# A change to a kernel

A Trainium2 kernel in raw Bass. Each change is traced through the code before it is run; then its result is given, and at the end why.

## The inputs

From the reference program:

~~~python
D_MODEL = 1024
BATCH = 1
SEQ = 256
DEPTH = 2
CHUNK = 64
N_MIXERS = 2
N_A_LAYERS = (DEPTH + 1) // 2
N_B_LAYERS = DEPTH // 2
EPS = 1e-6
RET_HEADS = 4
RET_QK_DIM = D_MODEL // RET_HEADS
RET_V_DIM = 2 * RET_QK_DIM
RET_V_WIDTH = RET_HEADS * RET_V_DIM
RET_IN_WIDTH = 2 * D_MODEL + 2 * RET_V_WIDTH
ROPE_BASE = 10000.0
SGU_BLOCK = 128
SGU_GROUPS = 8
SGU_FFN = 6 * D_MODEL
SGU_HALF = SGU_FFN // 2
SGU_GROUP_DIM = SGU_HALF // SGU_GROUPS
PEER_HEADS = 8
PEER_NKEYS = 128
PEER_EXPERTS = PEER_NKEYS * PEER_NKEYS
PEER_KEY_DIM = 256
PEER_HALF = PEER_KEY_DIM // 2
PEER_TOPK = 16
PEER_TOKEN_BLOCK = 128
DEPTH_2 = 1
MEM_LEN = 256
ATT_WIDTH = D_MODEL // 2
HEAD_DIM = 64
N_ATT_HEADS = ATT_WIDTH // HEAD_DIM
CONV_WIDTH = D_MODEL - ATT_WIDTH
CONV_K = 3
DILATED_PATTERNS = ((128, 1), (512, 4), (2048, 16))
N_MEM_HEADS = 4
MEM_HEAD_DIM = D_MODEL // N_MEM_HEADS
D_FF = 4 * D_MODEL
NORM_EPS = 1e-6
NEG_INF = -1e30
IN_COLS = 3 * ATT_WIDTH + 3 * CONV_WIDTH
def setup_inputs(seed=0):
    out = dict(first_inputs(seed))
    for name, value in second_inputs(seed + 1).items():
        if name != "x":
            out[name + "_2"] = value
    return out
def setup_inputs(seed=0):
    import zlib
    import numpy as np
    out = dict(_drawn_inputs(seed))
    spreads = {}
    factors = {'sgu_b_in': 4.619,
     'sgu_ln_g': 4.043,
     'sgu_ln_b': 7.774,
     'g_mix_2': 3.757,
     'g_attn_out_2': 8.0,
     'g_conv_out_2': 8.0,
     'g_xattn_2': 8.0,
     'g_mem_2': 8.0,
     'g_mlp_2': 4.993,
     'g_final_2': 2.736}
    for name, (base, spread) in spreads.items():
        noise = np.random.default_rng([zlib.crc32(name.encode()), seed]).standard_normal(out[name].shape)
        drawn = base * np.exp(spread * noise) if base else spread * noise
        out[name] = __import__('jax').numpy.asarray(drawn.astype(out[name].dtype))
    for name, factor in factors.items():
        out[name] = (out[name] * factor).astype(out[name].dtype)
    return out
~~~

## The kernel

This version passes the check below. Parts that the changes do not touch are left out, as marked.

~~~python
import collections
from contextlib import ExitStack
import numpy as np
import concourse.bass as bass
from concourse import mybir
F32 = mybir.dt.float32
F32R = mybir.dt.float32r
BF16 = mybir.dt.bfloat16
I32 = mybir.dt.int32
U32 = mybir.dt.uint32
ALU = mybir.AluOpType
ACT = mybir.ActivationFunctionType
AX_X = mybir.AxisListType.X
P = 128
D = 1024
S = 256
TT = S // P
KD = D // P
# ... lines 19 to 37 left out
R = 4
RH = 4
BN = 512
BK = 4
# ... lines 42 to 46 left out
ATT_PAIRS = 4
# ... lines 48 to 83 left out
    at, before, held = [], [], {}
# ... lines 85 to 102 left out
    place, before, held = [], [], {}
# ... lines 104 to 114 left out
def numbered(names):
    return {name: i for i, name in enumerate(names)}
def sums_in_order():
    out = [("ret_in", c) for c in range(11)] + [("ret_y", 0), ("ret_y", 1), ("ret_in", 11), ("ret_y", 2), ("ret_y", 3)] + [("ret_out", c) for c in range(2)]
# ... lines 119 to 125 stand in the diff
    return numbered(out)
def small_in_order():
    def turned(n):
        return [("hT", n, t, g) for t, g in (sorted(ALL, key=lambda p: p[1]) if n in BY_HALVES else ALL)]
    def mods(*vs):
        return [("mod", v, half) for v in vs for half in range(2)]
    out = turned(0) + [("first_mod", v) for v in range(2)] + [("ret_s", h) for h in range(RET_HEADS)] + mods(4) + [("ygT", b) for b in range(8)] + mods(5, 6)
    for l in range(2):
        hT = turned(1 + 2 * l)
        out += hT
        out += [("scores", l, c, t) for c in range(4) for t in range(TT)] + mods(7 + 4 * l)
        if l == 1:
            out += turned(6)
        if l == 0:
            out += mods(2, 3) + turned(2) + mods(8, 9)
# ... lines 141 to 147 stand in the diff
    out += turned(8)
    return numbered(out)
def two_blocks(nc, w, out):
    MATS = matrices(w)
    blocks, first_block_of = [], {}
    for name, ap, kt, ns in MATS:
        inner = len(ns) if name == ("w_out",) else 1
# ... lines 155 to 157 left out
        for n, kb in sorted(places, key=lambda place: place[1]) if inner > 1 else places:
            blocks.append(ap[n, kb].rearrange("p (k n) -> p k n", k=BK))
    SUM = sums_in_order()
    SMALL = small_in_order()
    pair_of = {name: i % 3 for name, i in SUM.items()}
# ... lines 163 to 168 stand in the diff
    ends_sum, mat_ends = {}, {}
    for (name, _, kt, ns) in MATS:
        for n in ns:
            label = name + (n - 6 if name == ("sgu_v",) else n,)
            last = block_of(name, n, kt // BK - 1)
            ends_sum[last] = ("kv", n + 1) if name == ("mem_kv",) else ("sum", SUM[label] + 1)
# ... lines 175 to 192 left out
    with ExitStack() as ctx:
# ... lines 194 to 200 left out
        ring = sb("ring", [P, R, BK, BN])
# ... lines 202 to 211 left out
        ident = sb("ident", [P, P])
        ones = sb("ones", [P, P])
# ... lines 214 to 224 left out
        def at(name, offset, *shape, dt=F32):
            assert offset + int(np.prod(shape)) <= ARENA, name
            return nc.alloc_sbuf_tensor_at(name, [P, *shape], dt, offset=arena_base + 4 * offset)[:]
        hT_high, hT_low = at("hT_high", 0, KD, S, dt=F32R), at("hT_low", 2048, KD, S, dt=F32R)
        hT = (hT_high, hT_low)
# ... lines 230 to 267 left out
        m_h = nc.alloc_sbuf_tensor_at("m_h", [P, TT, D], F32, offset=mod_base)[:]
        m_kT = nc.alloc_sbuf_tensor_at("m_kT", [P, KD, S], F32, offset=mod_base + 8192)[:]
        m_v = nc.alloc_sbuf_tensor_at("m_v", [P, TT, D], F32, offset=mod_base)[:]
# ... lines 271 to 277 stand in the diff
        b_att, b_mask, b_stat = at("b_att", 18696, TT, 512), at("b_mask", 21256, 384), at("b_stat", 22408, 2, 4, 4)
        b_rs, b_ga, b_cvn = at("b_rs", 20488, S), at("b_ga", 20744, 512), b_sq
        b_tap = b_qT
# ... lines 281 to 285 left out
        final_gain, mix_gain, x_gain, f_gain, out_gain = gain[:, 0, :], mod[:, 1, 1, :], gain[:, 1, :], gain[:, 0, :], gain[:, 1, :]
        pair = [ctx.enter_context(nc.psum_tensor(f"pair{i}", [P, 2, 512], F32)) for i in range(3)]
        small = [ctx.enter_context(nc.psum_tensor(f"small{i}", [P, 512], F32)) for i in range(2)]
        w_in = [sem(f"w_in{i}") for i in range(R + 2)]
# ... lines 290 to 292 left out
        sum_ready = sem("sum_ready")
        sum_taken = [sem(f"sum_taken{i}") for i in range(3)]
        small_ready = sem("small_ready")
# ... lines 296 to 327 left out
        sq_ready, cms_ready, croot_ready, mcv_ready = sem("sq_ready"), sem("cms_ready"), sem("croot_ready"), sem("mcv_ready")
        smax_ready, e_ready, p_ready = sem("smax_ready"), sem("e_ready"), sem("p_ready")
        arow_ready = sem("arow_ready")
        relu_ready, a_ready, a_low = sem("relu_ready"), sem("a_ready"), sem("a_low")
        out_ready, out_done = sem("out_ready"), sem("out_done")
        dve_step, act_step, pool_step = sem("dve_step"), sem("act_step"), sem("pool_step")
# ... lines 334 to 336 left out
            def did(ins, signal=step, value=None):
                if signal is step:
                    count[0] += 1
                    value = count[0]
                ins.then_inc(signal, 1)
                pending[signal.name] = (signal, value)
            def settle():
                for signal, value in pending.values():
                    eng.wait_ge(signal, value)
                pending.clear()
            return did, settle
        def wait_block_free(eng, old):
            if old in ends_sum:
                which, value = ends_sum[old]
                eng.wait_ge(kv_ready if which == "kv" else sum_ready, value)
            else:
                eng.wait_ge(w_used, old + 1 - sum(e <= old for e in ends_sum))
        def block_after(mat, n):
            return min(mat_ends[mat + (n,)][0] + 2, limit - 1)
        def taken_sum(name):
            return sum_taken[pair_of[name]], pair_uses[name] + 1
# ... lines 358 to 360 left out
        def sum_of(name):
            return pair[pair_of[name]]
        def small_of(name):
            return small[SMALL[name] % 2]
# ... lines 365 to 381 left out
        for after, count in zip((25, 25, 26, 27, 28, 29), RET_LATER):
# ... lines 383 to 422 left out
        def _(sp):
            sp.dma_start(col[:], w["cols"]).then_inc(c_in, 16)
            for k in range(KD):
                sp.dma_start(first_rows[k].rearrange("p a d -> p (a d)"), w["ada_w"][0, k * P:(k + 1) * P, 0:2 * D]).then_inc(first_in[k], 16)
                if k == 1:
                    sp.dma_start(x[:], w["x"][0].rearrange("(t p) d -> p t d", p=P)).then_inc(x_in, 16)
                    sp.dma_start(ident[:], w["ident"]).then_inc(cst_in, 16)
            for i in range(limit):
                if raw_before[i] is not None:
                    wait_block_free(sp, raw_before[i])
                if i in early:
                    l = query_first.index(i - 4 - early[i] + R)
                    if early[i] == R:
                        sp.wait_ge(sum_ready, SUM[("sgu_out", 1) if l else ("ret_out", 1)] + 1)
# ... lines 437 to 440 left out
                sp.dma_start(raws[raw_at[i]], blocks[i]).then_inc(w_in[raw_at[i]], 16)
# ... lines 442 to 450 left out
        def _(pool):
            def load_gain(dst, row, signal):
                pool.dma_start(dst, bc(row.rearrange("(a d) -> a d", a=1), [P, D])).then_inc(signal, 16)
            def gathers(l):
                for s in range(TT * PICKS):
# ... lines 456 to 459 left out
                    if s == OPEN_AT:
                        pool.wait_ge(small_ready, SMALL[("scores", l, 3, TT - 1)] + 1)
# ... lines 462 to 470 left out
                    if s == 6:
                        pool.wait_ge(sum_ready, SUM[("query", l, 1)] + 1)
# ... lines 473 to 478 left out
            def lows(blocks_here):
                for i in blocks_here:
                    pool.wait_ge(w_high, i + 1)
                    nc.gpsimd.tensor_tensor(raw_lows[raw_at[i]], raws[raw_at[i]], ring_high[:, high_at[i]].bitcast(F32), ALU.subtract)\
                        .then_inc(w_low_pool, 1)
            def convolution():
                G = nc.gpsimd
                did, settle = own(pool, pool_step)
                pool.wait_ge(conv_in_ready, 1)
                for q in range(4):
                    did(G.tensor_scalar(b_cv[:, q, :], b_uT[:, q, 0:S], col[:, 36 + q:37 + q], None, ALU.mult))
                settle()
                for tap, product in ((1, b_sq), (2, b_tap)):
# ... lines 492 to 501 stand in the diff
                l, part = MODS[v]
                if v in gain_rows:
                    n = sorted(gain_rows).index(v)
# ... lines 505 to 539 left out
        def _(pe):
            def open_sum(name):
                if pair_uses[name]:
                    pe.wait_ge(sum_taken[pair_of[name]], pair_uses[name])
            def open_small(name):
                i = SMALL[name]
                if i >= 2:
                    pe.wait_ge(small_taken[i % 2], i // 2)
# ... lines 548 to 564 left out
            def rows_product(name, mat, n, lhs, kt, before=None, apart=0):
# ... lines 566 to 570 left out
                for step in range(len(order) - apart):
# ... lines 572 to 575 left out
                    mm.then_inc(sum_ready if step == end else w_used, 1)
                for t in range(TT if apart else 0):
                    for step in range(len(order) - apart, len(order)):
# ... lines 579 to 581 left out
                        if t == TT - 1:
                            mm.then_inc(sum_ready if step == end else w_used, 1)
                    if t == 0:
                        mm.then_inc(half_ready, 1)
            def columns_product(name, mat, n, rhs, kt=KD, before=None, parts=None, during=None, tiles=range(4)):
                parts = range(kt // BK) if parts is None else parts
                if 0 in parts and 0 in tiles:
                    open_sum(name)
                acc = sum_of(name)
                for kb in parts:
                    if before:
                        before(kb)
                    i = first_block_of[mat + (n,)] + kb
                    high, low = split(i)
                    for nt in tiles:
                        if during and kb == parts[0]:
                            during(nt)
                        for k in range(BK):
                            kk = kb * BK + k
                            n_tile = slice(nt * P, (nt + 1) * P)
                            for j, (a, b) in enumerate(((high, rhs[0]), (high, rhs[1]), (low, rhs[0]))):
                                mm = nc.tensor.matmul(acc[:, nt // 2, nt % 2 * S:(nt % 2 + 1) * S], a[:, k, n_tile], b[:, kk, :],
                                                      start=(kk == 0 and nt % 2 == 0 and j == 0), stop=(kk == kt - 1 and j == 2),
                                                      skip_group_check=True)
                    if tiles[-1] == 3:
                        mm.then_inc(sum_ready if kb == kt // BK - 1 else w_used, 1)
            def first_columns_product():
# ... lines 609 to 611 left out
                for kb in range(2):
# ... lines 613 to 628 left out
                    mm.then_inc(sum_ready if kb else w_used, 1)
            def sum_mod(v):
                pe.wait_ge(ada_used, (v - 1) * KD)
                rows = summed(v)
                for half in range(2):
                    name = ("mod", v, half)
                    open_small(name)
                    nc.tensor.matmul(small_of(name)[:, :], ones[:], rows[:, half * 512:(half + 1) * 512],
                                     start=True, stop=True).then_inc(small_ready, 1)
            def sum_first_columns(v):
# ... lines 639 to 644 left out
                mm.then_inc(small_ready, 1)
# ... lines 646 to 655 left out
            def turn_group(n, h, t, g):
# ... lines 657 to 662 left out
                mm.then_inc(small_ready, 1)
            def turn_rows(n, h, tiles=range(TT)):
                if TT - 1 in tiles:
                    keep_running(("hT", n, tiles[0], 0), FILL.get(n, 0))
# ... lines 667 to 669 left out
            def first_tile(n, name, mat, c, step):
                if step == 0:
                    open_sum(name)
                    for g in range(2):
                        pe.wait_ge(*taken_small(("hT", n, 0, g)))
                tile_product(sum_of(name), mat, c, step, step, hT, 0, step == 0, step == 1)
            def second_tile(n, name, mat, c):
                for step in range(2):
                    pe.wait_ge(*taken_small(("hT", n, 1, step)))
                    tile_product(sum_of(name), mat, c, step, step, hT, 1, step == 0, step == 1).then_inc(sum_ready if step else w_used, 1)
# ... lines 680 to 684 left out
            def parts_of_hT(n):
                def wait(kb):
                    for t in range(TT):
                        pe.wait_ge(*taken_small(("hT", n, t, kb)))
                return wait
            def wait_hT(n):
                for t in range(TT):
                    for g in range(2):
                        pe.wait_ge(*taken_small(("hT", n, t, g)))
            def retention():
# ... lines 695 to 697 left out
                def attend(h):
                    name = ("ret_s", h)
                    pe.wait_ge(*taken_sum(("ret_in", h // 2)))
                    pe.wait_ge(*taken_sum(("ret_in", 2 + h // 2)))
# ... lines 702 to 709 left out
                    mm.then_inc(small_ready, 1)
                def gather_values(h):
                    name = ("ret_y", h)
                    pe.wait_ge(scores_ready, h + 1)
                    pe.wait_ge(*taken_sum(("ret_in", 4 + h)))
# ... lines 715 to 719 left out
                    nc.tensor.matmul(acc[:, 1, :], r_sT[:, h, S:S + P], vh[:, 1, :], start=False, stop=True)\
                        .then_inc(sum_ready, 1)
                def turn_head(h):
                    pe.wait_ge(yg_ready, h + 1)
                    for b in (2 * h, 2 * h + 1):
# ... lines 725 to 729 left out
                        mm.then_inc(small_ready, 1)
# ... lines 731 to 754 left out
            def peer(l):
# ... lines 756 to 758 left out
                def first_head():
                    name = ("query", l, 1)
                    open_sum(name)
                    for kb in range(2):
                        pe.wait_ge(*taken_small(("hT", n, 0, kb)))
                        pe.wait_ge(w_in[raw_at[first + kb]], 16 * raw_count[first + kb])
# ... lines 765 to 797 left out
                def scores(c):
                    pe.wait_ge(keys_in, 16 * (l + 1))
                    pe.wait_ge(*taken_sum(("query", l, c)))
                    for t in range(TT):
# ... lines 802 to 806 left out
                        mm.then_inc(small_ready, 1)
# ... lines 808 to 810 left out
                head_scores(sum_of(("query", l, 1))[:, 1, :], 0, (0,)).then_inc(first_scores, 1)
# ... lines 812 to 817 left out
                for g in range(2):
                    pe.wait_ge(*taken_small(("hT", n, 1, g)))
                head_terms((1,), (0, 1))
                head_terms((2,), (0,)).then_inc(query_head, 1)
                head_terms((2,), (1,)).then_inc(sum_ready, 1)
                pe.wait_ge(first_copied, l + 1)
                columns_product(("query", l, 1), ("query", l), 1, hT, parts=(0,), tiles=(0,))
                pe.wait_ge(*taken_sum(("query", l, 0)))
                for t in range(TT):
                    open_small(("scores", l, 0, t))
                    head_scores(small_of(("scores", l, 0, t)), t, (0, 1) if t else (1,)).then_inc(small_ready, 1)
                columns_product(("query", l, 1), ("query", l), 1, hT, parts=(0,), tiles=(1, 2, 3))
                columns_product(("query", l, 1), ("query", l), 1, hT, parts=(1,))
                def between(s):
                    if s in PIECES:
                        piece = PIECES.index(s) + 8
                        c, kb, nt = 1 + piece // 8, piece // 4 % 2, piece % 4
# ... lines 835 to 857 left out
                            first_tile(5, ("w_in", 2), ("w_in",), 2, step)
# ... lines 859 to 861 left out
                for i in range(UNITS):
# ... lines 863 to 881 left out
                    if h == PEER_HEADS - 1:
                        pe.wait_ge(uv_used, (l * TT + t + 1) * PICKS)
                        pe.sem_inc(sum_ready, 1)
            def memory_block(c, kb):
                if c == 0 and kb == 0:
                    wait_hT(6)
                    pe.wait_ge(*taken_sum(("query", 1, 2)))
# ... lines 889 to 908 left out
            def sgu():
# ... lines 910 to 920 left out
                def mix(b):
# ... lines 922 to 929 left out
                    mm.then_inc(small_ready, 1)
# ... lines 931 to 939 left out
            def softmax_turned(tag, h, blocks_of):
# ... lines 941 to 944 left out
                mm.then_inc(small_ready, 1)
            def hybrid():
                turn_rows(5, b_h, (1,))
                second_tile(5, ("w_in", 2), ("w_in",), 2)
                def att_scores(b):
                    name = ("att", b)
                    open_sum(name)
                    for j in range(2):
                        lo = j * HD
                        for t in range(TT):
                            keys = (t + 1) * P
                            mm = nc.tensor.matmul(sum_of(name)[:, j, t * S:t * S + keys], b_qT[lo:lo + HD, b, t * P:(t + 1) * P],
                                                  b_kT[lo:lo + HD, b, 0:keys], start=True, stop=True)
                    mm.then_inc(sum_ready, 1)
                def att_turn(b):
                    pe.wait_ge(e_ready, 4 * (b + 1))
                    for j in range(2):
                        softmax_turned("att", 2 * b + j, [b_e[:, b % 2, j, q * P:(q + 1) * P] for q in range(3)])
                def att_out(b):
                    for j in range(2):
                        pe.wait_ge(*taken_small(("attT", 2 * b + j)))
                    name = ("atto", b)
                    open_small(name)
                    for j in range(2):
                        h, pT = 2 * b + j, b_pT[b % 2][:, j, :]
                        o = [small_of(name)[:, (2 * t + j) * HD:(2 * t + j + 1) * HD] for t in range(TT)]
                        vh = b_v[:, :, h * HD:(h + 1) * HD]
                        nc.tensor.matmul(o[0], pT[:, 0:P], vh[:, 0, :], start=True, stop=True)
# ... lines 973 to 1009 stand in the diff
                    return tile_product(sum_of(("w_out", c)), ("w_out",), c, kb, kb, b_mT, t, kb == 0, kb == 1)
# ... lines 1011 to 1024 stand in the diff
                        if c == 1 and t == 1:
                            for tile in range(TT):
                                turn_group(7, b_h, tile, 0)
                        mm = out_tile(c, 1, t)
                    mm.then_inc(sum_ready, 1)
            def memory():
                def scores(h):
                    name = ("matt", h)
                    open_sum(name)
                    acc = sum_of(name)
# ... lines 1035 to 1038 left out
                    mm.then_inc(sum_ready, 1)
# ... lines 1040 to 1042 left out
                def attend(h):
# ... lines 1044 to 1051 left out
                    mm.then_inc(small_ready, 1)
# ... lines 1053 to 1062 left out
                pe.wait_ge(*taken_sum(("q_mem", 0)))
# ... lines 1064 to 1068 left out
                pe.wait_ge(*taken_sum(("q_mem", 1)))
# ... lines 1070 to 1100 left out
        def _(dve):
# ... lines 1102 to 1105 left out
            def lows(upto):
                while split_blocks[0] <= upto:
                    i = split_blocks[0]
                    if i not in low_by_pool:
                        dve.wait_ge(w_high, i + 1)
                        did(V.tensor_tensor(raw_lows[raw_at[i]], raws[raw_at[i]], ring_high[:, high_at[i]].bitcast(F32), ALU.subtract),
                            w_low, low_by_dve.index(i) + 1)
                    split_blocks[0] += 1
# ... lines 1114 to 1124 left out
            def adas(count):
                for j in range(ada_done[0], ada_done[0] + count):
# ... lines 1127 to 1133 left out
                    if k == KD - 1 and v > 7:
                        dve.wait_ge(small_ready, SMALL[("mod", v - 1, 1)] + 1)
# ... lines 1136 to 1149 left out
            def scale_row(v):
                scaled[0] += 1
                dve.wait_ge(mod_gain_in, 16 * scaled[0])
                for half in range(2):
                    name, part = ("mod", v, half), slice(half * 512, (half + 1) * 512)
                    dve.wait_ge(small_ready, SMALL[name] + 1)
# ... lines 1156 to 1193 left out
            def wait_tile(name, t):
                if t == 0:
                    dve.wait_ge(half_ready, {("ret_out", 1): 1, ("sgu_out", 1): 2, ("down", 1): 3}[name])
                else:
                    dve.wait_ge(sum_ready, SUM[name] + 1)
# ... lines 1199 to 1213 left out
            def product_by_halves(n, name, g, scale):
                dve.wait_ge(sum_ready, SUM[name] + 1)
                for t in range(TT):
                    xc = x[:, t, half(g)]
                    did(V.tensor_tensor(xc, xc, sum_of(name)[:, t, :], ALU.add), *(taken_sum(name) if t else (dve_step, None)))
                    settle()
                    if t == 0 and g == 0:
                        dve.wait_ge(gain_in[8 - n], 16 if n == 7 else 32)
                    did(V.tensor_tensor(b_h[:, t, half(g)], xc, scale[:, half(g)], ALU.mult), h_ready, h_count(n, t, g))
                if g:
                    settle()
                    dve.sem_inc(x_ready, TT)
            def add_product(name, c, tmp, gate=None):
                dve.wait_ge(sum_ready, SUM[name] + 1)
# ... lines 1228 to 1237 left out
            def first_modulations():
# ... lines 1239 to 1260 left out
                for v in range(2):
                    name = ("first_mod", v)
                    dve.wait_ge(small_ready, SMALL[name] + 1)
# ... lines 1264 to 1295 left out
            def rotate(c):
                name = ("ret_in", c)
                dve.wait_ge(sum_ready, SUM[name] + 1)
# ... lines 1299 to 1314 left out
            def retention():
                def decayed(h):
                    name = ("ret_s", h)
                    dve.wait_ge(small_ready, SMALL[name] + 1)
# ... lines 1319 to 1327 left out
                def gated(h):
# ... lines 1329 to 1334 left out
                    dve.wait_ge(*taken_sum(("ret_in", 8 + h)))
# ... lines 1336 to 1585 left out
            def add_experts(l, t):
                name = ("peer", l, t)
                dve.wait_ge(sum_ready, SUM[name] + 1)
# ... lines 1589 to 1597 left out
            def sgu():
# ... lines 1599 to 1603 left out
                for c in range(6):
# ... lines 1605 to 1608 left out
                    dve.wait_ge(sum_ready, SUM[name] + 1)
# ... lines 1610 to 1636 left out
                for b in range(CU // 2):
                    name = ("mixed", b)
                    dve.wait_ge(small_ready, SMALL[name] + 1)
# ... lines 1640 to 1646 left out
                    if b % 2 == 0:
                        dve.wait_ge(*taken_sum(("sgu_u", b // 2)))
# ... lines 1649 to 1658 left out
                lows(block_after(("sgu_out",), 0))
                add_product(("sgu_out", 0), 0, tmp, mod[:, 0, 2, :])
                lows(first_block_of[("sgu_out", 1)] + 2)
# ... lines 1662 to 1664 left out
                lows_and_adas(first_block_of[("sgu_out", 1)] + 3, (1, 1, 2))
                first_half_scaled(p_h, mod[:, 1, 1, :])
                last_product_and_norm(3, ("sgu_out", 1), tmp, mod[:, 0, 2, :], p_h, mod[:, 1, 1, :], mod[:, 1, 0, :], MOD[1, 3])
            def hybrid():
# ... lines 1669 to 1674 stand in the diff
                                            bc(b_mask[:, part].unsqueeze(1), [P, 2, keys]), ALU.add), *(taken_sum(name) if t else (dve_step, None)))
                    settle()
                    for t in range(TT):
                        did(V.tensor_reduce(stat[:, 0, 2 * t:2 * t + 2], b_e[:, b % 2, :, t * P:t * P + (t + 1) * P], AX_X, ALU.max))
                    settle()
                    did(V.tensor_scalar(stat[:, 1, :], stat[:, 0, :], -(HD ** -0.5), None, ALU.mult), smax_ready, b + 1)
                def att_sum(b):
                    stat = b_stat[:, b % 2]
                    dve.wait_ge(e_ready, 4 * (b + 1))
                    did(V.reciprocal(stat[:, 3, :], stat[:, 2, :]))
                    settle()
                def att_take(b):
                    name, split_heads = ("atto", b), dict(t=TT, j=2)
                    dve.wait_ge(small_ready, SMALL[name] + 1)
                    did(V.tensor_tensor(b_att[:, :, b * P:(b + 1) * P].rearrange("p t (j e) -> p t j e", j=2),
                                        small_of(name)[:, 0:2 * P].rearrange("p (t j e) -> p t j e", **split_heads),
                                        bc(b_stat[:, b % 2, 3, :].rearrange("p (t j) -> p t j", **split_heads).unsqueeze(3), [P, TT, 2, HD]), ALU.mult),
                        *taken_small(name))
                    settle()
                out_first = first_block_of[("w_out", 0)]
                for c in (2, 0, 1):
                    lows(block_after(("w_in",), c))
# ... lines 1697 to 1712 stand in the diff
                did(V.tensor_tensor(b_uT[:, :, 2:258], sum_of(name)[:, :, :].rearrange("p a (b t) -> p (a b) t", t=S), b_cgT, ALU.mult),
# ... lines 1714 to 1727 stand in the diff
                dve.sem_inc(cms_ready, 1)
                dve.wait_ge(croot_ready, 1)
                did(V.reciprocal(rstd[:], root[:]))
                settle()
                for t in range(TT):
                    did(V.scalar_tensor_tensor(out=b_att[:, t, :], in0=b_att[:, t, :], scalar=rstd[:, t:t + 1], in1=b_ga,
                                               op0=ALU.mult, op1=ALU.mult), arow_ready, t + 1)
                for t in range(TT):
# ... lines 1736 to 1741 stand in the diff
                did(V.tensor_scalar(b_rs, small_of(name)[:, 0:S], 1.0 / 512, EPS, ALU.mult, ALU.add), *taken_small(name))
                settle()
                dve.sem_inc(cms_ready, 1)
# ... lines 1745 to 1747 left out
                for q in range(4):
                    did(V.scalar_tensor_tensor(out=b_cvn[:, q, :], in0=b_cv[:, q, :], scalar=col[:, 32 + q:33 + q], in1=b_rs,
                                               op0=ALU.mult, op1=ALU.mult))
                settle()
                dve.sem_inc(mcv_ready, 1)
# ... lines 1753 to 1760 stand in the diff
            def memory():
                lows(block_after(("q_mem",), 0))
                dve.wait_ge(root_ready, norm_count(7, 1))
# ... lines 1764 to 1769 left out
                def head_max(h):
                    name, hm = ("matt", h), hp[h % 2]
                    dve.wait_ge(sum_ready, SUM[name] + 1)
                    did(V.tensor_reduce(hm[:, 0:2], sum_of(name)[:, :, 0:S], AX_X, ALU.max))
                    settle()
                    did(V.tensor_tensor(hm[:, 2:4], hm[:, 0:2], ms[:], ALU.mult), smax_ready, ATT_PAIRS + h + 1)
                def head_probs(h):
                    name, hm = ("matt", h), hp[h % 2]
                    dve.wait_ge(e_ready, 2 * (HEADS + h + 1))
                    dve.sem_inc(taken_sum(name)[0], 1)
# ... lines 1780 to 1806 left out
            def mlp():
# ... lines 1808 to 1825 left out
                dve.wait_ge(sum_ready, SUM[("down", 0)] + 1)
# ... lines 1827 to 1857 left out
        def _(act):
# ... lines 1859 to 1861 left out
            def highs(upto):
                while split_blocks[0] <= upto:
                    i = split_blocks[0]
                    if high_before[i] is not None:
                        wait_block_free(act, high_before[i])
                    act.wait_ge(w_in[raw_at[i]], 16 * raw_count[i])
                    did(A.activation(ring_high[:, high_at[i]], raws[raw_at[i]], ACT.Copy), w_high, i + 1)
                    split_blocks[0] += 1
# ... lines 1870 to 1922 left out
            def take_hT(n, groups=ALL):
                for t, g in groups:
                    name = ("hT", n, t, g)
                    act.wait_ge(small_ready, SMALL[name] + 1)
# ... lines 1927 to 1932 left out
            def take_small(name, dst, src):
                act.wait_ge(small_ready, SMALL[name] + 1)
                did(A.activation(dst, src, ACT.Copy), *taken_small(name))
            def take_sum(name, dst, func=ACT.Copy):
                act.wait_ge(sum_ready, SUM[name] + 1)
                did(A.activation(dst, sum_of(name)[:, :, :], func), *taken_sum(name))
            def columns(t):
                return t.rearrange("p (a b) t -> p a (b t)", b=2)
# ... lines 1941 to 1944 left out
            def retention():
# ... lines 1946 to 1955 left out
                def yg_high(h):
                    for b in (2 * h, 2 * h + 1):
                        act.wait_ge(small_ready, SMALL[("ygT", b)] + 1)
                        high_of(r_ygT[0][:, 2 * b:2 * b + 2, :].rearrange("p f t -> p (f t)"), small_of(("ygT", b))[:, :])
                def head_root(h):
                    hm = hp[h % 2]
                    act.wait_ge(sum_ready, SUM[("ret_y", h)] + 1)
# ... lines 1963 to 2002 left out
            def peer(l):
# ... lines 2004 to 2024 left out
                act.wait_ge(sum_ready, SUM[("query", l, 0)] + 1)
# ... lines 2026 to 2085 left out
            def sgu():
# ... lines 2087 to 2092 left out
                for c in range(6):
# ... lines 2094 to 2097 left out
                    act.wait_ge(sum_ready, SUM[name] + 1)
# ... lines 2099 to 2124 left out
            def hybrid():
# ... lines 2126 to 2133 left out
                def take_turned(b):
                    for j in range(2):
                        name = ("attT", 2 * b + j)
                        take_small(name, b_pT[b % 2][:, j, :], small_of(name)[:, 0:384])
                out_first = first_block_of[("w_out", 0)]
                for c, dst in ((2, b_v), (0, columns(b_qT)), (1, columns(b_kT))):
                    highs(block_after(("w_in",), c))
                    take_sum(("w_in", c), dst)
# ... lines 2142 to 2150 stand in the diff
                exponentials(3)
# ... lines 2152 to 2164 stand in the diff
                settle()
# ... lines 2166 to 2175 stand in the diff
                act.wait_ge(mcv_ready, 1)
                high_of(b_mT[0][:, 4:8, :], b_cvn)
                highs(out_first + 5)
                take_hT(7, ((0, 0), (1, 0)))
            def memory():
                take_hT(7, ((0, 1), (1, 1)))
                def queries(c):
                    take_sum(("q_mem", c), columns(n_qT[:, 4 * c:4 * c + 4, :]))
                def exponentials(h):
                    act.wait_ge(smax_ready, ATT_PAIRS + h + 1)
                    if h >= 2:
                        act.wait_ge(*taken_small(("mattT", h - 2)))
                    for t in range(TT):
                        did(A.activation(n_p[:, h % 2, t, :], sum_of(("matt", h))[:, t, 0:S], ACT.Exp, bias=hp[h % 2][:, 2 + t:3 + t],
                                         scale=rstd[:, t:t + 1], accum_out=hp[h % 2][:, 4 + t:5 + t]), e_ready, 2 * (HEADS + h) + t + 1)
                def turned_and_out(h):
                    for g in (h, h + 1):
                        take_small(("mattT", g), n_pT[:, g % 2, :, :].rearrange("p m t -> p (m t)"), small_of(("mattT", g))[:, :])
                    for g in (h, h + 1):
                        act.wait_ge(small_ready, SMALL[("matto", g)] + 1)
# ... lines 2196 to 2209 left out
            def mlp():
                take_hT(8, ((0, 1), (1, 1)))
                for c in range(8):
# ... lines 2213 to 2219 left out
                    act.wait_ge(sum_ready, SUM[name] + 1)
# ... lines 2221 to 2316 left out
~~~

## The check

Each version is built for the chip and then run in the instruction-level simulator with its race detector on. The run must end, and the outputs must be finite and agree with the reference within bounds. A version can fail by a data race, a semaphore race, a deadlock, NaN or inf, wrong values, a read of memory that it has not written, or a refusal by the build. The simulator fills memory that was never written with NaN and refuses most reads of bytes that still belong to an earlier tile.

## Change 1, to the kernel above

~~~diff
--- before.py
+++ after.py
@@ -119,7 +119,7 @@
     out += [("query", 0, c) for c in range(4)] + [("peer", 0, t) for t in range(TT)]
     out += [("sgu_v", c) for c in range(6)] + [("sgu_u", c) for c in range(6)] + [("sgu_out", c) for c in range(2)]
     out += [("query", 1, c) for c in range(4)] + [("peer", 1, t) for t in range(TT)]
-    out += [("w_in", 2), ("w_in", 0), ("w_in", 1), ("att", 0), ("att", 1), ("w_in", 4), ("att", 2), ("att", 3), ("w_in", 5), ("w_in", 3)]
+    out += [("w_in", 2), ("w_in", 0), ("w_in", 1), ("att", 0), ("att", 1), ("att", 2), ("w_in", 4), ("att", 3), ("w_in", 5), ("w_in", 3)]
     out += [("w_out", c) for c in range(2)]
     out += [("q_mem", 0), ("matt", 0), ("matt", 1), ("q_mem", 1), ("matt", 2), ("matt", 3)]
     out += [("o_mem", c) for c in range(2)] + [("up", c) for c in range(8)] + [("down", c) for c in range(2)]
@@ -141,7 +141,7 @@
             out += [("mixed", b) for b in range(CU // 2)] + mods(10)
     def heads_turned(b):
         return [("attT", 2 * b), ("attT", 2 * b + 1)]
-    out += turned(5) + heads_turned(0) + [("atto", 0)] + heads_turned(1) + heads_turned(2) + [("atto", 1), ("atto", 2)] + heads_turned(3) + [("atto", 3)]
+    out += turned(5) + [name for b in range(ATT_PAIRS) for name in heads_turned(b) + [("atto", b)]]
     out += [("att_rows", t) for t in range(TT)] + [("conv_sq",)] + turned(7)
     for h in range(0, MEM_HEADS, 2):
         out += [("mattT", h), ("mattT", h + 1), ("matto", h), ("matto", h + 1)]
@@ -163,6 +163,9 @@
     for l in range(2):
         first, second, third = (pair_of[("query", l, c)] for c in range(3))
         pair_of |= {("query", l, 2): first, ("query", l, 3): second, ("peer", l, 0): third, ("peer", l, 1): second}
+    turn_on = [("w_in", 5), ("w_in", 3)] + [name for name in SUM if SUM[name] > SUM[("w_in", 3)]]
+    pair_of |= {name: (pair_of[name] + 1) % 3 for name in turn_on} | {("w_in", 4): pair_of[("w_in", 2)]}
+    pair_of |= {("att", b): pair_of[("w_in", b % 2)] for b in range(ATT_PAIRS)}
     pair_uses = {name: sum(pair_of[other] == pair_of[name] for other in SUM if SUM[other] < SUM[name]) for name in SUM}
     def block_of(mat, n, step):
         return first_block_of[mat + (n,)] + step * (2 if mat == ("w_out",) else 1)
@@ -271,7 +274,7 @@
         m_row_gain = nc.alloc_sbuf_tensor_at("m_row_gain", [P, D], F32, offset=mod_base + 8192)[:]
         b_h = at("b_h", 4096, TT, D)
         b_qT, b_kT, b_v = at("b_qT", 4096, 4, S), at("b_kT", 5120, 4, S), at("b_v", 6144, TT, 512)
-        b_bgT, b_cgT, b_uT = at("b_bgT", 7168, 4, S), at("b_cgT", 8192, 4, S), at("b_uT", 9216, 4, 258)
+        b_cgT, b_uT = at("b_cgT", 8192, 4, S), at("b_uT", 9216, 4, 258)
         b_cv, b_sq = at("b_cv", 10248, 4, S), at("b_sq", 11272, 4, S)
         b_mT = (at("b_m_high", 12296, KD, S, dt=F32R), at("b_m_low", 14344, KD, S, dt=F32R))
         b_e, b_pT = at("b_e", 16392, 2, 2, 384), (at("b_pT_even", 17928, 2, 384), at("b_pT_odd", 21640, 2, 384))
@@ -492,10 +495,6 @@
                     pool.wait_ge(tap_ready, 4 * tap)
                     did(G.tensor_tensor(b_cv, b_cv, product, ALU.add))
                     settle()
-                pool.wait_ge(*taken_sum(("w_in", 3)))
-                did(G.tensor_tensor(b_cv, b_cv, b_bgT, ALU.mult))
-                settle()
-                did(G.tensor_tensor(b_sq, b_cv, b_cv, ALU.mult), sq_ready, 1)
             experts = w["peer_uv"].rearrange("l e a d -> (l e) (a d)")
             gain_rows = {v: w["norm_mix" if part == 1 else "norm_ffn"][l:l + 1] for v, (l, part) in enumerate(MODS) if v and part in (1, 4)}
             def load_gain_and_bias(v):
@@ -973,37 +972,36 @@
                         nc.tensor.matmul(o[1], pT[:, P:2 * P], vh[:, 0, :], start=True, stop=False)
                         mm = nc.tensor.matmul(o[1], pT[:, 2 * P:3 * P], vh[:, 1, :], start=False, stop=True)
                     mm.then_inc(small_ready, 1)
-                def chunk(c, kb, during=None):
-                    columns_product(("w_in", c), ("w_in",), c, hT, parts=(kb,), during=during)
+                def chunk(c, kb, at={}, tiles=range(4)):
+                    columns_product(("w_in", c), ("w_in",), c, hT, parts=(kb,), during=lambda nt: at[nt]() if nt in at else None, tiles=tiles)
+                def att_rows_turned():
+                    for t in range(TT):
+                        pe.wait_ge(arow_ready, t + 1)
+                        name = ("att_rows", t)
+                        open_small(name)
+                        for q in range(4):
+                            mm = nc.tensor.transpose(small_of(name)[:, q * P:(q + 1) * P], b_att[:, t, q * P:(q + 1) * P], ident[:])
+                        mm.then_inc(small_ready, 1)
+                def turn_0_scores_2():
+                    att_turn(0)
+                    att_scores(2)
                 columns_product(("w_in", 0), ("w_in",), 0, hT)
                 columns_product(("w_in", 1), ("w_in",), 1, hT)
+                chunk(4, 0, tiles=(0, 1))
                 for c in range(2):
                     pe.wait_ge(*taken_sum(("w_in", c)))
                 att_scores(0)
-                chunk(4, 0)
                 att_scores(1)
-                chunk(4, 1)
-                att_turn(0)
-                att_scores(2)
-                chunk(5, 0)
+                chunk(4, 0, tiles=(2, 3))
+                chunk(4, 1, {2: turn_0_scores_2})
                 pe.wait_ge(*taken_sum(("w_in", 2)))
                 att_out(0)
-                att_turn(1)
                 att_scores(3)
-                chunk(5, 1)
-                att_turn(2)
-                att_out(1)
-                chunk(3, 0)
-                att_out(2)
+                chunk(5, 0, {1: lambda: att_turn(1)})
+                chunk(5, 1, {0: lambda: att_out(1), 1: lambda: att_turn(2), 3: lambda: att_out(2)})
                 att_turn(3)
-                chunk(3, 1, lambda nt: att_out(3) if nt == 1 else None)
-                for t in range(TT):
-                    pe.wait_ge(arow_ready, t + 1)
-                    name = ("att_rows", t)
-                    open_small(name)
-                    for q in range(4):
-                        mm = nc.tensor.transpose(small_of(name)[:, q * P:(q + 1) * P], b_att[:, t, q * P:(q + 1) * P], ident[:])
-                    mm.then_inc(small_ready, 1)
+                chunk(3, 0, {2: lambda: att_out(3)})
+                chunk(3, 1, {3: att_rows_turned})
                 for t in range(TT):
                     pe.wait_ge(*taken_small(("att_rows", t)))
                 def out_tile(c, kb, t):
@@ -1011,14 +1009,14 @@
                 for c in range(2):
                     open_sum(("w_out", c))
                     for t in range(TT):
+                        if c == 0 and t == 1:
+                            pe.wait_ge(sq_ready, 1)
+                            open_small(("conv_sq",))
+                            for q in range(4):
+                                mm = nc.tensor.matmul(small_of(("conv_sq",))[:, 0:S], ones[:], b_sq[:, q, :], start=(q == 0), stop=(q == 3))
+                            mm.then_inc(small_ready, 1)
                         mm = out_tile(c, 0, t)
                     mm.then_inc(w_used, 1)
-                    if c == 0:
-                        pe.wait_ge(sq_ready, 1)
-                        open_small(("conv_sq",))
-                        for q in range(4):
-                            mm = nc.tensor.matmul(small_of(("conv_sq",))[:, 0:S], ones[:], b_sq[:, q, :], start=(q == 0), stop=(q == 3))
-                        mm.then_inc(small_ready, 1)
                 pe.wait_ge(mcv_ready, 2)
                 for c in range(2):
                     for t in range(TT):
@@ -1669,6 +1667,8 @@
                 def att_max(b):
                     name, stat = ("att", b), b_stat[:, b % 2]
                     dve.wait_ge(sum_ready, SUM[name] + 1)
+                    if b >= 2:
+                        dve.wait_ge(small_ready, SMALL[("attT", 2 * (b - 2) + 1)] + 1)
                     for t in range(TT):
                         part, keys = slice(t * P, t * P + (t + 1) * P), (t + 1) * P
                         did(V.tensor_tensor(b_e[:, b % 2, :, part], sum_of(name)[:, :, t * S:t * S + keys],
@@ -1697,16 +1697,19 @@
                 did(V.memset(b_uT[:, :, 0:2], 0.0))
                 dve.wait_ge(hyb_in, 16 * 2)
                 att_max(0)
+                att_max(1)
                 lows(block_after(("w_in",), 4) - 1)
-                att_max(1)
-                lows(block_after(("w_in",), 4))
                 att_sum(0)
                 att_max(2)
+                lows(block_after(("w_in",), 4))
+                att_take(0)
                 att_sum(1)
-                att_take(0)
+                att_max(3)
                 lows(block_after(("w_in",), 5) - 1)
-                att_max(3)
+                att_take(1)
+                att_sum(2)
                 lows(block_after(("w_in",), 5))
+                att_take(2)
                 name = ("w_in", 5)
                 dve.wait_ge(sum_ready, SUM[name] + 1)
                 dve.wait_ge(*taken_sum(("w_in", 4)))
@@ -1714,14 +1717,10 @@
                     *taken_sum(name))
                 settle()
                 dve.sem_inc(conv_in_ready, 1)
-                att_sum(2)
-                att_take(1)
+                att_sum(3)
                 lows(out_first)
-                att_sum(3)
-                att_take(2)
                 att_take(3)
                 dve.sem_inc(att_ready, 1)
-                lows(out_first + 1)
                 dve.wait_ge(att_sq, 1)
                 did(V.tensor_scalar(ms[:], hs[:, 0:2], 1.0 / 512, EPS, ALU.mult, ALU.add))
                 settle()
@@ -1736,6 +1735,11 @@
                     name = ("att_rows", t)
                     low_of(b_mT[1][:, 0:4, t * P:(t + 1) * P], b_mT[0][:, 0:4, t * P:(t + 1) * P],
                            small_of(name)[:, :].rearrange("p (k t) -> p k t", t=P), name)
+                name = ("w_in", 3)
+                dve.wait_ge(sum_ready, SUM[name] + 1)
+                dve.wait_ge(pool_step, 6)
+                did(V.tensor_tensor(b_cv, b_cv, sum_of(name)[:, :, :].rearrange("p a (b t) -> p (a b) t", t=S), ALU.mult), *taken_sum(name))
+                settle()
                 lows(out_first + 2)
                 name = ("conv_sq",)
                 dve.wait_ge(small_ready, SMALL[name] + 1)
@@ -1753,8 +1757,8 @@
                 low_of(b_mT[1][:, 4:8, :], b_mT[0][:, 4:8, :], b_cvn)
                 settle()
                 dve.sem_inc(mcv_ready, 1)
+                product_by_halves(7, ("w_out", 0), 0, x_gain)
                 lows(out_first + 5)
-                product_by_halves(7, ("w_out", 0), 0, x_gain)
                 lows_hT(7, ((0, 0), (1, 0)))
                 product_by_halves(7, ("w_out", 1), 1, x_gain)
                 lows_hT(7, ((0, 1), (1, 1)))
@@ -2142,9 +2146,9 @@
                 exponentials(0)
                 highs(block_after(("w_in",), 4) - 1)
                 exponentials(1)
+                take_turned(0)
+                highs(block_after(("w_in",), 4))
                 take_sum(("w_in", 4), columns(b_cgT))
-                highs(block_after(("w_in",), 4))
-                take_turned(0)
                 exponentials(2)
                 highs(block_after(("w_in",), 5) - 1)
                 take_turned(1)
@@ -2152,13 +2156,12 @@
                 highs(block_after(("w_in",), 5))
                 take_turned(2)
                 highs(out_first)
+                take_turned(3)
                 act.wait_ge(conv_in_ready, 1)
                 for tap, dst in ((1, b_sq), (2, b_tap)):
                     for q in range(4):
                         did(A.activation(dst[:, q, :], b_uT[:, q, tap:tap + S], ACT.Copy,
                                          scale=col[:, 36 + 4 * tap + q:37 + 4 * tap + q]), tap_ready, 4 * (tap - 1) + q + 1)
-                take_turned(3)
-                highs(out_first + 1)
                 act.wait_ge(att_ready, 1)
                 for t in range(TT):
                     did(A.activation(junk[:, t * 512:(t + 1) * 512], b_att[:, t, :], ACT.Square, accum_out=hs[:, t:t + 1]))
@@ -2166,10 +2169,12 @@
                 act.sem_inc(att_sq, 1)
                 act.wait_ge(cms_ready, 1)
                 did(A.activation(root[:], ms[:], ACT.Sqrt), croot_ready, 1)
-                take_sum(("w_in", 3), columns(b_bgT))
+                highs(out_first + 1)
                 for t in range(TT):
                     act.wait_ge(small_ready, SMALL[("att_rows", t)] + 1)
                     high_of(b_mT[0][:, 0:4, t * P:(t + 1) * P], small_of(("att_rows", t))[:, :].rearrange("p (k t) -> p k t", t=P))
+                act.wait_ge(*taken_sum(("w_in", 3)))
+                did(A.activation(b_sq, b_cv, ACT.Square), sq_ready, 1)
                 highs(out_first + 2)
                 act.wait_ge(cms_ready, 2)
                 did(A.activation(b_rs, b_rs, ACT.Sqrt), croot_ready, 2)
~~~

### Trace

1. Hunks in order.
- SUM: ("att", 2) moves before ("w_in", 4).
- SMALL: attT/atto become turn, out, turn, out.
- pair_of: w_in 4 shares w_in 2's pair. att b uses the pair of w_in b%2. w_in 5, w_in 3 and all later names turn by one.
- b_bgT is dropped.
- Pool's convolution loses the wait on w_in 3, the gate product and the square.
- PE hybrid is reordered, with w_in 4 split by tiles.
- conv_sq moves between the two tiles of w_out 0.
- DVE: a guard in att_max, a new order, the w_in 3 product on PSUM, and w_out 0's product before lows(out_first + 5).
- Act: new order, squares b_cv, no longer copies w_in 3.

2. Does PE finish sums in SUM order? w_in 0, w_in 1, att 0, att 1; then att 2 inside chunk(4, 1) at nt 2, before that chunk's last matmul signals w_in 4; then att 3, w_in 5, w_in 3. This equals the new list, so every `SUM[name] + 1` names its own product.

3. Pairs, with w_in 2 at n. The passing rule is i % 3. New: w_in 2, w_in 4, w_in 5, w_out 1 on n; w_in 0, att 0, att 2, w_in 3, q_mem 0 on n+1; w_in 1, att 1, att 3, w_out 0 on n+2. w_in 5 was n+2 and becomes n; w_in 3 was n and becomes n+1. `pair_uses` is computed afterwards, from SUM. Each open_sum waits for the preceding user: w_in 4 for w_in 2, att 2 for att 0, w_in 5 for w_in 4, w_in 3 for att 2. Increments of each sum_taken therefore stay in order.

4. Does splitting chunk(4, 0) break accumulation or w_used? Tiles 0,1 use bank 0 of the pair, start at nt 0; tiles 2,3 use bank 1, start at nt 2. The Trainium skill's PSUM page says a start clears written bits of its bank only; att 0 and att 1 lie in other pairs. `if tiles[-1] == 3` gives one w_used for the block, and open_sum runs only with tile 0. The count holds.

5. SMALL order on PE, first slot a: attT0 a, attT1 a+1, atto0 a+2, attT2 a+3, attT3 a+4, atto1 a+5, and so on to atto3 a+11, att_rows a+12 and a+13, conv_sq a+14. Calls run turn 0, out 0, turn 1, out 1, turn 2, out 2, turn 3, out 3, rows, conv_sq. They agree.

6. Is b_e overwritten while PE still turns it? att_scores(3) now precedes att_turn(1), so the sum alone no longer protects b_e[1]. The new line `dve.wait_ge(small_ready, SMALL[("attT", 2 * (b - 2) + 1)] + 1)` waits for attT3 at b=3 and attT1 at b=2. Covered.

7. b_stat: att_sum(0) waits e_ready 4 before att_max(2); att_sum(1) waits e_ready 8 before att_max(3). att_take(0) precedes att_sum(2), and att_take(1) precedes att_sum(3). No reciprocal is lost. b_pT: take_turned(2) waits for attT4, which follows atto0 and atto1 on PE; matmuls complete in program order, so the even buffer has been read.

8. Can the reorder deadlock? PE att_turn(0) needs e_ready 4, from Act after att_max(0). att_scores(2) needs att 0 taken. Act take_turned(0) then frees attT; its w_in 4 copy needs only chunk(4, 1) finished. att_out(0) needs attT0/1 taken. attT3 needs atto0 taken, and DVE reaches att_take(0) after att_max(2) and one lows, whose high Act makes right after take_turned(0). DVE att_max(3) needs attT3, obtainable since att_take(0) came earlier. No cycle up to here.

9. Middle: chunk(5, 1) at nt 0 needs attT2/3 taken; Act has only highs before that, on slots freed by w_in 1 or chunk(4, 0). At nt 1, attT5 needs atto1 taken, from att_take(1) after lows(block_after 5, minus 1). At nt 3, att_out(2) needs take_turned(2), after exponentials(3), which needs att_max(3), already issued before att_take(1). The definition of mat_ends is left out; taking its first element as either the first or the last block leaves the order free of a cycle.

10. End: att_out(3) in chunk(3, 0) needs take_turned(3), behind highs(out_first). With four high slots that replaces w_in 5's first block, freed by then. att_rows_turned at nt 3 of chunk(3, 1) needs arow_ready: att_take(3), Act's taps and squares, root, reciprocal. The taps need conv_in_ready, which follows w_in 5. None of these needs w_in 3 complete.

11. The w_in 3 product: who finished b_cv? Pool does 4 tensor_scalar products and 2 adds, each through `did`, so pool_step ends at 6, and `own` starts a local count there. `dve.wait_ge(pool_step, 6)` needs all six. The operands are b_cv [P,4,256] in SBUF and a rearranged pair of 4 x 256; one PSUM input is legal on VectorE, and the column layout matches the removed copy's `columns`. taken_sum(w_in 3) now comes only from DVE.

12. Act's square waits `taken_sum(("w_in", 3))`, so DVE's write of b_cv has landed. It writes b_sq, which Pool read in step 5; the chain pool_step 6, DVE product, sum_taken orders that. conv_sq then waits sq_ready, and DVE's b_cvn (the same bytes) waits for conv_sq. b_tap on b_qT is written after conv_in_ready, hence after att 3.

13. w_out: PE waits sq_ready between tiles of c 0. Act reaches the square after the att_rows highs and DVE's product; DVE reaches that product after att_rows lows. Neither needs w_out. Block out_first+1's low now comes in lows(out_first + 2), whose high follows the square; PE needs it only for c=1. Closed.

14. Moved product_by_halves(7, w_out 0): its sum needs only out_first+2, already low, plus mcv_ready 2 signalled just before. If out_first+3 is lowered only afterwards, PE waits in c=1, and lows(out_first + 5) then runs with slots freed by the c=0 and c=1 first halves. No cycle.

15. Removing Pool's wait on w_in 3 frees later Pool instructions earlier. The lines after convolution() in Pool's program are left out, so whether a gain load leant on that wait cannot be settled; no printed line shows it.

16. Forecast: the riskiest new access is Act's square into b_sq from b_cv, closed by `pool_step` 6 and the sum_taken wait; b_e reuse closes by the new guard. No printed line leads to a failure, so a pass is expected, with the unseen Pool tail as remaining doubt.

Verdict before the run: it passes the check (chance of passing: 80 in 100).

### Result

The version passed the check. It also gave the right result on a Trainium2 chip.

## Why change 1 passed

A near version failed with a data race:

~~~text
RaceCondition: Single-core race (core 0)
WRITE(ring) without proper synchronization with prior op READ(ring_low_49) which is PE instruction #4878, but this WRITE is only synchronized with PE instructions through #4875. The current op is SDMA packets on HWDGE queue of SP (qSPDynamicHW) engines 0,1,2,3,4,5,6,7,8,9,10,11,12,13,14,15 (#194 on engine 0).
Prior Instruction I-8664 :  PE Matmult out=[dt.float32@pair2_set+512:[[1024, 128], [1, 256]]] in=[dt.float32r@hT_high_50_set+1024:[[2048, 128], [1, 256]], dt.float32r@ring_low_49_set+6400:[[8192, 128], [1, 128]]] start_tensor_calc=False stop_tensor_calc=False tile_size=(128, 128) tile_position=(0, 0) 
[cut]
~~~

From that version to this one:

~~~diff
--- before.py
+++ after.py
@@ -120,5 +120,5 @@
     out += [("sgu_v", c) for c in range(6)] + [("sgu_u", c) for c in range(6)] + [("sgu_out", c) for c in range(2)]
     out += [("query", 1, c) for c in range(4)] + [("peer", 1, t) for t in range(TT)]
-    out += [("w_in", 2), ("w_in", 0), ("w_in", 1), ("att", 0), ("att", 1), ("w_in", 4), ("att", 2), ("att", 3), ("w_in", 5), ("w_in", 3)]
+    out += [("w_in", 2), ("w_in", 0), ("w_in", 1), ("att", 0), ("att", 1), ("att", 2), ("w_in", 4), ("att", 3), ("w_in", 5), ("w_in", 3)]
     out += [("w_out", c) for c in range(2)]
     out += [("q_mem", 0), ("matt", 0), ("matt", 1), ("q_mem", 1), ("matt", 2), ("matt", 3)]
@@ -275,5 +275,5 @@
         b_h = at("b_h", 4096, TT, D)
         b_qT, b_kT, b_v = at("b_qT", 4096, 4, S), at("b_kT", 5120, 4, S), at("b_v", 6144, TT, 512)
-        b_bgT, b_cgT, b_uT = at("b_bgT", 7168, 4, S), at("b_cgT", 8192, 4, S), at("b_uT", 9216, 4, 258)
+        b_cgT, b_uT = at("b_cgT", 8192, 4, S), at("b_uT", 9216, 4, 258)
         b_cv, b_sq = at("b_cv", 10248, 4, S), at("b_sq", 11272, 4, S)
         b_mT = (at("b_m_high", 12296, KD, S, dt=F32R), at("b_m_low", 14344, KD, S, dt=F32R))
@@ -1722,5 +1722,4 @@
                 att_take(3)
                 dve.sem_inc(att_ready, 1)
-                lows(out_first + 1)
                 dve.wait_ge(att_sq, 1)
                 did(V.tensor_scalar(ms[:], hs[:, 0:2], 1.0 / 512, EPS, ALU.mult, ALU.add))
~~~

The easiest place to break is the count on `sum_ready`. PE runs `chunk(4, 1, {2: turn_0_scores_2})`, so `att_scores(2)` signals before tiles 2 and 3 of w_in 4's last block are multiplied. The count only names the right product because the list now reads `("att", 2), ("w_in", 4)`. `ends_sum[last] = ... ("sum", SUM[label] + 1)` takes its value from that list, and `wait_block_free` makes SP wait for it before refilling the block's raw slot.

The near version kept `("w_in", 4), ("att", 2)`. The increment of att 2 then met w_in 4's value, and SP's DMA could overwrite the last block of w_in 4.

The message fits. Offset 1024 in `hT_high` is kk 4, the first k of kb 1. Offset 6400 in the ring's lows is 3 × 2048 + 256, so slot 3, k 0, nt 2. The output is bank 1 of the pair. The low product is the third matmul of that group, #4878, so #4875 is likely the last matmul of `att_scores(2)`, exactly where the DMA's synchronization ends. The rule comes from the code's counting, and the message shows its breach: a numbered wait holds only if PE signals in SUM order.

The trace in hindsight. Step 2 decided it by comparing PE's finishing order with the list, though it did not name the ring refill through `ends_sum`.

Step 9 is false in "Act has only highs before that": `take_sum(("w_in", 4), ...)` and `exponentials(2)` also precede `take_turned(1)`. Neither waits for `att_out(1)`, so its conclusion stands. Step 13's "whose high follows the square" holds only for block out_first+2: `highs(out_first + 1)` stands before the square, which does not change that step's conclusion.

Steps 8, 9, 10 and 14 rest on the left-out `mat_ends` or slot placement. Step 10's "replaces w_in 5's first block" assumes slots taken in turn. Step 11 assumes the left-out start of `own` and no other user of `pool_step`. Step 15 left Pool's later instructions open. The simulator pass settles these deadlock and race doubts for the checker. The chip run shows a right result, but does not prove that no race exists.

To carry over. When work is nested inside an unfinished product and waits are numbered from a list, compare the list with the order of the final increments, including the values that free weight-buffer slots for the next DMA.
